# A change to a kernel

A Trainium2 kernel in raw Bass. Each change is traced through the code before it is run; then its result is given, and at the end why.

## The inputs

From the reference program:

~~~python
D_MODEL = 1024
BATCH = 1
SEQ = 256
DEPTH = 2
N_A_LAYERS = DEPTH // 2
N_B_LAYERS = DEPTH - N_A_LAYERS
S5_GROUP = 16
S5_GROUPS = D_MODEL // S5_GROUP
S5_STATE = 64
N_HEADS = 16
HEAD_DIM = D_MODEL // N_HEADS
MOBA_BLOCK = 256
MOBA_TOPK = 3
Q_CHUNK = 32
D_FF = 256 * ((8 * D_MODEL // 3 + 255) // 256)
EPS = 1e-6
NEG = -1e30
kernel_name = 'hybrid_s5_moba_macaron_yoco'
_drawn_inputs = setup_inputs
def setup_inputs(seed: int = 0) -> dict:
    key = jax.random.key(seed)
    ks = jax.random.split(key, 22)
    f32 = jnp.float32
    n_a, n_b = N_A_LAYERS, N_B_LAYERS
    G, P, GC = S5_GROUPS, S5_STATE, S5_GROUP
    def nrm(k, shape, scale):
        return jax.random.normal(k, shape, f32) * scale
    def gain(k, shape):
        return 1.0 + 0.02 * jax.random.normal(k, shape, f32)
    n_idx = jnp.arange(P, dtype=f32)
    return {
        'x': jax.random.normal(ks[0], (BATCH, SEQ, D_MODEL), f32),
        'ffn1_norm': gain(ks[1], (DEPTH, D_MODEL)),
        'ffn1_w_in': nrm(ks[2], (DEPTH, D_MODEL, 2 * D_FF), D_MODEL ** -0.5),
        'ffn1_w_out': nrm(ks[3], (DEPTH, D_FF, D_MODEL), D_FF ** -0.5),
        'mix_norm': gain(ks[4], (DEPTH, D_MODEL)),
        'ffn2_norm': gain(ks[5], (DEPTH, D_MODEL)),
        'ffn2_w_in': nrm(ks[6], (DEPTH, D_MODEL, 2 * D_FF), D_MODEL ** -0.5),
        'ffn2_w_out': nrm(ks[7], (DEPTH, D_FF, D_MODEL), D_FF ** -0.5),
        's5_a_re': -0.5 + 0.01 * jax.random.normal(ks[8], (n_a, G, P), f32),
        's5_a_im': math.pi * n_idx + 0.01 * jax.random.normal(ks[9], (n_a, G, P), f32),
        's5_b_re': nrm(ks[10], (n_a, G, P, GC), (2 * GC) ** -0.5),
        's5_b_im': nrm(ks[11], (n_a, G, P, GC), (2 * GC) ** -0.5),
        's5_c_re': nrm(ks[12], (n_a, G, GC, P), P ** -0.5),
        's5_c_im': nrm(ks[13], (n_a, G, GC, P), P ** -0.5),
        's5_d': nrm(ks[14], (n_a, D_MODEL), 1.0),
        's5_log_step': jax.random.uniform(ks[15], (n_a, G), f32, math.log(1e-3), math.log(1e-1)),
        's5_w_glu': nrm(ks[16], (n_a, D_MODEL, 2 * D_MODEL), D_MODEL ** -0.5),
        'kv_norm': gain(ks[17], (D_MODEL,)),
        'w_kv': nrm(ks[18], (D_MODEL, 2 * D_MODEL), D_MODEL ** -0.5),
        'w_q': nrm(ks[19], (n_b, D_MODEL, D_MODEL), D_MODEL ** -0.5),
        'w_o': nrm(ks[20], (n_b, D_MODEL, D_MODEL), D_MODEL ** -0.5),
        'final_norm': gain(ks[21], (D_MODEL,)),
    }
def setup_inputs(seed=0):
    import zlib
    import numpy as np
    out = dict(_drawn_inputs(seed))
    spreads = {}
    factors = {'ffn1_norm': 4.609,
     'mix_norm': 5.778,
     'ffn2_norm': 5.108,
     's5_a_re': 8.0,
     's5_b_re': 2.77,
     's5_b_im': 2.745,
     's5_c_re': 2.786,
     's5_c_im': 2.774,
     'kv_norm': 7.363,
     'final_norm': 2.751}
    for name, (base, spread) in spreads.items():
        noise = np.random.default_rng([zlib.crc32(name.encode()), seed]).standard_normal(out[name].shape)
        drawn = base * np.exp(spread * noise) if base else spread * noise
        out[name] = __import__('jax').numpy.asarray(drawn.astype(out[name].dtype))
    for name, factor in factors.items():
        out[name] = (out[name] * factor).astype(out[name].dtype)
    return out
~~~

## The kernel

This version passes the check below. Parts that the changes do not touch are left out, as marked.

~~~python
import math
from contextlib import ExitStack
import concourse.bass as bass
from concourse import mybir
ALU = mybir.AluOpType
ACT = mybir.ActivationFunctionType
F32 = mybir.dt.float32
F32R = mybir.dt.float32r
AX_X = mybir.AxisListType.X
P = 128
TOK = 256
TT = TOK // P
D = 1024
DT = D // P
FF = 2816
FT = FF // P
HEADS = 16
HD = D // HEADS
PAIRS = HEADS // 2
SW = P + TOK
EPS = 1e-6
S5_G, S5_J, S5_N = 64, 16, 64
GP = S5_G // 2
PPT = GP // DT
STEP = 4
CH = TOK // STEP
NB = 512
HB = NB // 2
KU = 2
UW = KU * NB
RAW = 6
WS = 4
LEAD = 3
SMALLS = 27
BD_STEPS = 11
NEG = -1e30
ROUND = 1.5 * 2.0 ** 23
TWO_PI = (6.28125, 0.0019350051879882812, 2.0 * math.pi - 6.28125 - 0.0019350051879882812)
PI_LOW = 3.1415925
PHASES = [
# ... lines 41 to 45 left out
WEIGHTS = ("in0", "out0", "glu", "in1", "out1", "k", "v", "in2", "out2", "q", "o", "in3", "out3")
X_OF = {2: [(2, 1)], 4: [(3, 0), (4, 1)], 8: [(5, 0)], 10: [(6, 0)]}
FINAL = 12
class Phase:
    def __init__(self, n, name, blocks, kt, xbuf):
        self.n, self.name, self.blocks, self.kt, self.xbuf = n, name, blocks, kt, xbuf
        self.upb = kt // KU
        self.units = blocks * self.upb
def plan():
    out, unit, block, drained, acts, hid, sq, xt, xs, kq = [], 0, 0, 0, 0, 0, 0, 0, 0, 0
# ... lines 56 to 58 left out
        p.drained0, p.kq0 = drained, kq
# ... lines 60 to 69 left out
def trunk(nc, io, out):
    phases = plan()
# ... lines 72 to 74 left out
    def sb(name, shape, dt=F32, where=None):
        return (where or ctx).enter_context(nc.sbuf_tensor(name, shape, dt))
    def sem(name):
        return ctx.enter_context(nc.semaphore(name))
    with ctx:
# ... lines 80 to 85 left out
        prod = sb("prod", [P, 2, TT, HB])
        act_out = sb("act_out", [P, TT, HB])
        ident = sb("ident", [P, P])
        gains = sb("gains", [P, 7, DT])
# ... lines 90 to 111 left out
            pr = sb("pr", [P, 2, 2, SW], F32, area)
            pt = sb("pt", [P, 2, 2, SW], F32, area)
        hid_hi = sb("hid_hi", [P, FT, TOK], F32R)
        hid_lo = sb("hid_lo", [P, FT, TOK], F32R)
# ... lines 116 to 133 left out
        q_sb = sb("q_sb", [P, DT, TOK])
        kq = sb("kq", [P, TT, NB])
        o_tok = sb("o_tok", [P, 2, TT, P])
        mn = sb("mn", [P, HEADS, TT])
        rsum = sb("rsum", [P, 2, 2 * TT])
        last_gain = sb("last_gain", [P, D])
        x_hi, x_lo = (x0_hi, x1_hi), (x0_lo, x1_lo)
        fin = sb("fin", [P, TT, D])
        ps = ctx.enter_context(nc.psum_tensor("ps", [P, 8, 512], F32))
        KT, TA, TB = 4, 6, 7
        HN_BANK = (4, 5, 6, 7)
        def bank(gb, tok):
            return 2 * ((gb + 1) % 2) + tok
        landed = [sem(f"landed{i}") for i in range(RAW)]
        hi_done = sem("hi_done")
        lo_done = sem("lo_done")
        unit_used = sem("unit_used")
        tok0_done = sem("tok0_done")
        drained = sem("drained")
        kq_drained = sem("kq_drained")
        act_ready = sem("act_ready")
        hid_turned = sem("hid_turned")
        hid_hi_done = sem("hid_hi_done")
        hid_ready = sem("hid_ready")
        x_in = [sem(f"x_in{c}") for c in range(DT // 2)]
        h_in = [sem(f"h_in{q}") for q in range(TT)]
# ... lines 160 to 165 left out
        h_turned = sem("h_turned")
        x_hi_done = sem("x_hi_done")
        x_ready = sem("x_ready")
        gain_in = sem("gain_in")
        s5_exp = sem("s5_exp")
# ... lines 171 to 188 left out
        kq_ready = sem("kq_ready")
# ... lines 190 to 206 left out
        bank_read = {}
# ... lines 208 to 222 left out
        turned = {nc_: i for i, nc_ in enumerate((n, c) for n in (2, 4, 8, 10) for c in range(DT // 2))}
        NORM = {0: 1, 5: 4, 6: 4, 7: 4, 3: 3, 9: 5, 11: 6}
# ... lines 225 to 227 left out
        def _(sp):
            def load(gu):
                p, v = units[gu]
                if gu >= RAW:
                    sp.wait_ge(lo_done, gu - RAW + 1)
                b, j = divmod(v, p.upb)
                sp.dma_start(raw[:, gu % RAW, :], io[WEIGHTS[p.n]][b, :, j * UW:j * UW + UW])\
                  .then_inc(landed[gu % RAW], 16)
            for c in range(DT // 2):
                sp.dma_start(xt[:, 2 * c:2 * c + 2, :], io["xt"][:, 2 * c:2 * c + 2, :])\
                  .then_inc(x_in[c], 16)
                load(c)
            for q in range(TT):
                sp.dma_start(h[:, q, :], io["x"][q, :, :]).then_inc(h_in[q], 16)
            for gu in range(DT // 2, len(units)):
                load(gu)
            for n in range(2):
                for q in range(TT):
                    cols = slice(NB * n, NB * n + NB)
                    sp.wait_ge(out_ready, TT * n + q + 1)
                    sp.dma_start(out[q, :, cols], fin[:, q, cols]).then_inc(out_sent, 16)
            sp.wait_ge(out_sent, 16 * 2 * TT)
        @block.gpsimd
        def _(pool):
            pool.memset(ident[:, :], 0.0).then_inc(pool_step, 1)
            pool.memset(mhalf[:, :], -0.5).then_inc(consts, 1)
            pool.wait_ge(pool_step, 1)
# ... lines 255 to 271 left out
            steps = [7]
            def link(ins):
                ins.then_inc(pool_step, 1)
                steps[0] += 1
                pool.wait_ge(pool_step, steps[0])
            def tt(o, a, b, op):
                link(pool.tensor_tensor(o, a, b, op))
            def ts(o, a, s1, s2, op0=ALU.mult, op1=ALU.add):
                link(pool.tensor_scalar(o, a, s1, s2, op0, op1))
            def inverse_rms(n):
                count, parts = sq_at[n]
                pool.wait_ge(sq_done, count)
                tt(ms[:, :], ss[:, :, 0], ss[:, :, 1], ALU.add)
                for c in range(2, parts):
                    tt(ms[:, :], ms[:, :], ss[:, :, c], ALU.add)
                ts(ms[:, :], ms[:, :], 1.0 / D, EPS)
                pool.tensor_tensor(rs[:, :], ms[:, :], mhalf[:, :], ALU.pow).then_inc(rs_ready, 1)
            (A_RE, A_IM, LS, DTM, XA, TH, KK, RR, COS, MAG, SIN, HALF, LR, LI, NR, DEN, FR, FI,
             T1, T2, PR, PI, QR, QI, MAG4, UR, UI) = range(27)
            def s(i):
                return sm[:, i, :]
            def cmul(o_r, o_i, a_r, a_i, b_r, b_i, t1, t2):
                tt(t1, a_r, b_r, ALU.mult)
                tt(t2, a_i, b_i, ALU.mult)
                tt(o_r, t1, t2, ALU.subtract)
                tt(t1, a_r, b_i, ALU.mult)
                tt(t2, a_i, b_r, ALU.mult)
                tt(o_i, t1, t2, ALU.add)
# ... lines 300 to 338 left out
            def wide(i):
                return s(i).unsqueeze(2).broadcast_to([P, GP, S5_J])
            def t(i):
                return tmp[:, i, :].rearrange("p (g j) -> p g j", j=S5_J)
# ... lines 343 to 358 left out
                def b(i):
                    return s(i).unsqueeze(2).broadcast_to([P, GP, w])
                def part(k):
                    a = tmp[:, 2 * k:2 * k + 2, :].rearrange("p a x -> p (a x)")[:, 0:GP * w]
                    return a.rearrange("p (g c) -> p g c", c=w)
# ... lines 364 to 369 left out
            made["s5"] = steps[0]
            pool.wait_ge(unit_used, phases[1].unit0 + phases[1].units)
            for d in range(DT):
                b = d % 2
# ... lines 374 to 406 left out
            inverse_rms(8)
            pool.wait_ge(unit_used, phases[8].unit0 + phases[8].units)
            for q0, c0, w in ((0, 0, P), (P, P, TOK)):
                pool.iota(dist[:, c0:c0 + w], [[1, w]], base=-q0, channel_multiplier=-1,
                          allow_small_or_imprecise_dtypes=True).then_inc(dist_ready, 1)
            pool.wait_ge(dist_ready, 2)
            for q0, c0, w in ((0, 0, P), (P, P, TOK)):
# ... lines 414 to 423 left out
        def _(act):
            act.dma_start(gains[:, :, :], io["gains"]).then_inc(par_in, 16)
            act.dma_start(skip[:, :], io["skip"]).then_inc(par_in, 16)
            act.dma_start(sm[:, 0, :], io["a_re"]).then_inc(s5_a_in, 16)
# ... lines 428 to 437 left out
            def split(gu):
                if gu >= len(units):
                    return
                act.wait_ge(landed[gu % RAW], 16 * (gu // RAW + 1))
                if gu >= WS:
                    act.wait_ge(unit_used, gu - WS + 1)
                act.activation(w_hi[:, gu % WS, :], raw[:, gu % RAW, :], ACT.Copy)\
                   .then_inc(hi_done, 1)
            def block_done(p, b, q):
                if q == 0:
                    act.wait_ge(tok0_done, p.block0 + b + 1)
                else:
                    act.wait_ge(unit_used, p.unit0 + (b + 1) * p.upb)
            def gate(p, b):
                for q in range(TT):
                    block_done(p, b, q)
                    if b == 0 and q == 0 and p.name == "in":
                        act.wait_ge(rs_ready, NORM[p.n])
                    if p.block0 + b > 0:
                        act.wait_ge(drained, p.drained0 + TT * (b - 1) + q + 1)
                    act.wait_ge(sq_done, tally["sq"])
                    if p.name == "in":
                        act.activation(act_out[:, q, :], ps[:, bank(p.block0 + b, q), 0:HB],
                                       ACT.Silu, scale=rs[:, q:q + 1]).then_inc(act_ready, 1)
                    else:
                        act.activation(act_out[:, q, :], ps[:, bank(p.block0 + b, q), HB:NB],
                                       ACT.Sigmoid).then_inc(act_ready, 1)
            def high_hidden(p, b):
                hb = p.hid0 + b
                act.wait_ge(hid_turned, hb + 1)
                act.activation(hid_hi[:, 2 * b:2 * b + 2, :].rearrange("p f x -> p (f x)"),
                               ps[:, KT + hb % 2, :], ACT.Copy).then_inc(hid_hi_done, 1)
            def squares(p, b, w):
                for q in range(TT):
                    act.wait_ge(drained, p.drained0 + TT * b + q + 1)
                    act.wait_ge(sq_done, tally["sq"])
                    tally["sq"] += 1
                    act.activation(act_out[:, q, :] if w == HB else
                                   act_out[:, :, :].rearrange("p q x -> p (q x)"),
                                   h[:, q, w * b:w * b + w], ACT.Square,
                                   accum_out=ss[:, q, b:b + 1]).then_inc(sq_done, 1)
            def high_x(n, c):
                act.wait_ge(h_turned, turned[n, c] + 1)
                for gain, buf in X_OF[n]:
                    for i in range(2):
                        d = 2 * c + i
                        act.activation(x_hi[buf][:, d, :],
                                       ps[:, TA + turned[n, c] % 2, i * TOK:i * TOK + TOK],
                                       ACT.Copy, scale=gains[:, gain, d:d + 1]).then_inc(x_hi_done, 1)
            def drain_kq(p, b):
                if b == 0:
                    act.wait_ge(rs_ready, NORM[p.n])
                for q in range(TT):
                    block_done(p, b, q)
                    if p.kq0 or b:
                        act.wait_ge(kq_turned, p.kq0 + TT * b)
                    act.activation(kq[:, q, :], ps[:, bank(p.block0 + b, q), :], ACT.Copy,
                                   scale=rs[:, q:q + 1]).then_inc(kq_drained, 1)
            def after(p, b, j):
                if p.name in ("in", "glu") and j == 0:
                    gate(p, b)
                if p.name == "in" and j == 2:
                    high_hidden(p, b)
                if p.name == "glu" and j == 1:
                    squares(p, b, HB)
                    high_x(p.n, b)
                if p.name in ("out", "o") and j == 0:
                    squares(p, b, NB)
                if p.n in (4, 8, 10) and j == 1:
                    for c in (2 * b, 2 * b + 1):
                        high_x(p.n, c)
                if p.name in ("k", "q") and j == 0:
                    drain_kq(p, b)
            def dense(n, chained=True):
                p = phases[n]
                for b in range(p.blocks):
                    for j in range(p.upb):
                        if b:
                            after(p, b - 1, j)
                        elif chained:
                            after(phases[n - 1], phases[n - 1].blocks - 1, j)
                        split(p.unit0 + b * p.upb + j + LEAD)
                        if n == 0 and b == 0 and j == 1:
                            s5_angles()
            def s5_angles():
                act.wait_ge(s5_small, 1)
                act.activation(sm[:, 9, :], sm[:, 4, :], ACT.Exp).then_inc(s5_exp, 1)
                act.activation(sm[:, 10, :], sm[:, 7, :], ACT.Sin).then_inc(s5_exp, 1)
                act.activation(sm[:, 11, :], sm[:, 7, :], ACT.Sin, scale=0.5).then_inc(s5_exp, 1)
            act.wait_ge(par_in, 32)
            for d in range(DT):
                if d % 2 == 0:
                    act.wait_ge(x_in[d // 2], 16)
                act.activation(x_hi[0][:, d, :], xt[:, d, :], ACT.Copy, scale=gains[:, 0, d:d + 1])\
                   .then_inc(x_hi_done, 1)
                if d == 1:
                    split(0)
# ... lines 535 to 551 left out
            def input_tile(d):
                act.wait_ge(hn_turned, d // 2 + 1)
                act.activation(u[:, d, :].rearrange("p (s c) -> p s c", c=CH),
                               ps[:, HN_BANK[d // 2], d % 2 * TOK:d % 2 * TOK + TOK]
                               .rearrange("p (c s) -> p s c", s=STEP),
                               ACT.Copy, scale=gains[:, 1, d:d + 1]).then_inc(u_ready, 1)
            def prep_copy(d):
                act.wait_ge(prep_done, d + 1)
                if d >= 2:
                    act.wait_ge(v_done, d - 1)
                for r, b in ((0, TA), (1, TB)):
                    act.activation(w2_t[:, d % 2, r, :, :].rearrange("p s x -> p (s x)"), ps[:, b, :],
                                   ACT.Copy).then_inc(prep_copied, 1)
            def k_copy(d):
                act.wait_ge(k_done, d + 1)
                if d >= 2:
                    act.wait_ge(y_done, d - 1)
                act.activation(k_t[:, d % 2, :, :].rearrange("p s x -> p (s x)"),
                               ps[:, TA, 0:P], ACT.Copy).then_inc(k_copied, 1)
            def gelu(d):
                act.wait_ge(y_done, d + 1)
                if d >= 2:
                    act.wait_ge(x_ready, DT + d - 1)
                act.activation(prod[:, 0, d % 2, :].rearrange("p (c s) -> p c s", s=STEP),
                               ps[:, 4 + d % 2, 0:TOK].rearrange("p (s c) -> p c s", c=CH),
                               ACT.Gelu_apprx_tanh).then_inc(z_ready, 1)
                act.wait_ge(z_ready, d + 1)
                act.activation(x_hi[0][:, d, :], prod[:, 0, d % 2, :], ACT.Copy).then_inc(x_hi_done, 1)
            prep_copy(0)
            for d in range(DT):
# ... lines 582 to 592 left out
            gelu(DT - 1)
            dense(2, False)
            dense(3)
            act.dma_start(last_gain[:, :], io["last_gain"].broadcast_to([P, D])).then_inc(gain_in, 16)
            for n in range(4, 10):
                dense(n)
            def exps(i):
                if i >= 2:
                    act.wait_ge(t_done, i - 1)
                for g in range(2):
                    for q, a, w in ((0, 0, P), (1, P, TOK)):
                        act.wait_ge(mn_ready, 4 * i + 2 * g + q + 1)
                        act.activation(pr[:, i % 2, g, a:a + w], sc[:, i % 2, g, a:a + w], ACT.Exp,
                                       scale=-1.0, bias=mn[:, 2 * i + g, q:q + 1]).then_inc(exp_done, 1)
            def pt_copy(i):
                act.wait_ge(t_done, i + 1)
                if i >= 2:
                    act.wait_ge(o_done, i - 1)
                for g in range(2):
                    act.activation(pt[:, i % 2, g, :], ps[:, 2 + g, 0:SW], ACT.Copy)\
                       .then_inc(pt_ready, 1)
            def high_o(i):
                act.wait_ge(o_turned, i + 1)
                act.activation(x_hi[1][:, i, :], ps[:, 5, 0:TOK], ACT.Copy).then_inc(x_hi_done, 1)
            exps(0)
            drain_kq(phases[9], 1)
            exps(1)
            for i in range(PAIRS + 2):
                if i < PAIRS:
                    pt_copy(i)
                if i + 2 < PAIRS:
                    exps(i + 2)
                if i >= 2:
                    high_o(i - 2)
            dense(10, False)
            dense(11)
            dense(12)
            squares(phases[12], 1, NB)
        @block.vector
        def _(dve):
            tally = {"x": 0, "step": 0}
            def link(ins):
                ins.then_inc(dve_step, 1)
                tally["step"] += 1
                dve.wait_ge(dve_step, tally["step"])
            def split(gu):
                if gu >= len(units):
                    return
                dve.wait_ge(hi_done, gu + 1)
                dve.tensor_tensor(w_lo[:, gu % WS, :], raw[:, gu % RAW, :],
                                  w_hi[:, gu % WS, :].bitcast(F32), ALU.subtract)\
                   .then_inc(lo_done, 1)
            def block_done(p, b, q):
                if q == 0:
                    dve.wait_ge(tok0_done, p.block0 + b + 1)
                else:
                    dve.wait_ge(unit_used, p.unit0 + (b + 1) * p.upb)
            def low_x(src, dst, d, gain=None):
                tally["x"] += 1
                dve.wait_ge(x_hi_done, tally["x"])
                if gain is None:
                    ins = dve.tensor_tensor(dst[1][:, d, :], src, dst[0][:, d, :].bitcast(F32),
                                            ALU.subtract)
                else:
                    ins = dve.scalar_tensor_tensor(dst[1][:, d, :], src, gains[:, gain, d:d + 1],
                                                   dst[0][:, d, :].bitcast(F32),
                                                   ALU.mult, ALU.subtract)
                ins.then_inc(x_ready, 1)
            def low_turned(n, c):
                dve.wait_ge(x_hi_done, tally["x"] + 2 * len(X_OF[n]))
                for gain, buf in X_OF[n]:
                    for i in range(2):
                        low_x(ps[:, TA + turned[n, c] % 2, i * TOK:i * TOK + TOK],
                              (x_hi[buf], x_lo[buf]), 2 * c + i, gain)
            def gated(p, b):
                for q in range(TT):
                    dve.wait_ge(act_ready, p.acts0 + TT * b + q + 1)
                    gb = p.block0 + b
                    if p.name == "in":
                        hb = p.hid0 + b
                        if hb >= 2:
                            dve.wait_ge(hid_turned, hb - 1)
                        dve.scalar_tensor_tensor(prod[:, hb % 2, q, :], ps[:, bank(gb, q), HB:NB],
                                                 rs[:, q:q + 1], act_out[:, q, :],
                                                 ALU.mult, ALU.mult).then_inc(drained, 1)
                    else:
                        cols = slice(HB * b, HB * b + HB)
                        link(dve.tensor_tensor(prod[:, 0, q, :], ps[:, bank(gb, q), 0:HB],
                                               act_out[:, q, :], ALU.mult))
                        dve.tensor_tensor(h[:, q, cols], h[:, q, cols], prod[:, 0, q, :], ALU.add)\
                           .then_inc(drained, 1)
            def low_hidden(p, b):
                hb = p.hid0 + b
                dve.wait_ge(hid_hi_done, hb + 1)
                dve.tensor_tensor(hid_lo[:, 2 * b:2 * b + 2, :].rearrange("p f x -> p (f x)"),
                                  ps[:, KT + hb % 2, :],
                                  hid_hi[:, 2 * b:2 * b + 2, :].rearrange("p f x -> p (f x)")
                                  .bitcast(F32), ALU.subtract).then_inc(hid_ready, 1)
            def residual(p, b):
                for q in range(TT):
                    block_done(p, b, q)
                    cols = slice(NB * b, NB * b + NB)
                    dve.scalar_tensor_tensor(h[:, q, cols], ps[:, bank(p.block0 + b, q), :],
                                             0.5 if p.name == "out" else 1.0, h[:, q, cols],
                                             ALU.mult, ALU.add).then_inc(drained, 1)
            def values(p, b):
                if b == 0:
                    dve.wait_ge(rs_ready, NORM[p.n])
                for q in range(TT):
                    block_done(p, b, q)
                    dve.tensor_scalar(v_sb[:, q, HEADS // 2 * b:HEADS // 2 * (b + 1), 0:HD],
                                      ps[:, bank(p.block0 + b, q), :]
                                      .rearrange("p (n x) -> p n x", x=HD),
                                      rs[:, q:q + 1], None, ALU.mult).then_inc(drained, 1)
            def turned_kq(p, b):
                for c in range(2):
                    t = p.kq0 + 2 * b + c
                    d = 4 * b + 2 * c
                    dve.wait_ge(kq_turned, t + 1)
                    dst = (k_sb if p.name == "k" else q_sb)[:, d:d + 2, :]
                    dve.tensor_scalar(dst.rearrange("p f x -> p (f x)"), ps[:, KT + c, :],
                                      1.0 if p.name == "k" else HD ** -0.5, None, ALU.mult)\
                       .then_inc(kq_ready, 1)
            def after(p, b, j):
                if p.name in ("in", "glu") and j == 0:
                    gated(p, b)
                if p.name == "in" and j == 2:
                    low_hidden(p, b)
                if p.name == "glu" and j == 1:
                    low_turned(p.n, b)
                if p.name in ("out", "o") and j == 0:
                    residual(p, b)
                if p.n in (4, 8, 10) and j == 1:
                    for c in (2 * b, 2 * b + 1):
                        low_turned(p.n, c)
                if p.name == "v" and j == 0:
                    values(p, b)
                if p.name in ("k", "q") and j == 1:
                    turned_kq(p, b)
            def score_banks(i):
                return (0, 1) if i % 2 else (6, 7)
            def bias_min(i):
                dve.wait_ge(s_done, i + 1)
# ... lines 736 to 738 left out
                for g in range(2):
                    n = 2 * i + g
                    for q, a, w in ((0, 0, P), (1, P, TOK)):
                        dve.tensor_tensor_reduce(out=sc[:, i % 2, g, a:a + w],
# ... lines 743 to 745 left out
                                                 accum_out=mn[:, n, q:q + 1]).then_inc(mn_ready, 1)
            def dense(n, chained=True):
                p = phases[n]
                for b in range(p.blocks):
                    for j in range(p.upb):
                        if b:
                            after(p, b - 1, j)
                        elif chained:
                            after(phases[n - 1], phases[n - 1].blocks - 1, j)
                        split(p.unit0 + b * p.upb + j + LEAD)
                        if n == 9 and b == 1 and j == 3:
                            bias_min(0)
# ... lines 758 to 771 left out
            for c in range(2):
                for q in range(TT):
                    dve.tensor_scalar(hn[:, q, NB * c:NB * c + NB], h[:, q, NB * c:NB * c + NB],
                                      rs[:, q:q + 1], None, ALU.mult).then_inc(hn_ready, 1)
            def table(t, d):
                return t[:, PPT * d:PPT * d + PPT, :].unsqueeze(2).broadcast_to([P, PPT, 2, CH])
            def wait_steps(n):
                tally["step"] += n
                dve.wait_ge(dve_step, tally["step"])
            def scan_tile(d):
# ... lines 782 to 792 left out
                dve.tensor_tensor(rot_in[:, :, 1, :], rot_a[:, :, 1, :], rot_b[:, :, 0, :],
                                  ALU.subtract).then_inc(dve_step, 1)
                wait_steps(2)
                dve.wait_ge(bd_ready, BD_STEPS * (d + 1))
# ... lines 797 to 808 left out
                dve.tensor_tensor(states[:, b, :, 0, :], rot_a[:, :, 0, :], rot_b[:, :, 1, :],
                                  ALU.subtract).then_inc(st_ready, 1)
                dve.tensor_tensor(states[:, b, :, 1, :], rot_a[:, :, 1, :], rot_b[:, :, 0, :],
                                  ALU.add).then_inc(st_ready, 1)
            def add_skip(d):
                dve.wait_ge(k_copied, d + 1)
                dve.scalar_tensor_tensor(k_t[:, d % 2, 0, :], eye[:, :], skip[:, d:d + 1],
                                         k_t[:, d % 2, 0, :], ALU.mult, ALU.add).then_inc(k_ready, 1)
            for d in range(DT + 2):
# ... lines 818 to 822 left out
                if d >= 2:
                    low_x(prod[:, 0, d % 2, :], (x_hi[0], x_lo[0]), d - 2)
            dense(2, False)
            for n in range(3, 10):
                dense(n)
            def normalise(i):
                dve.wait_ge(o_done, i + 1)
                if i >= 2:
                    dve.wait_ge(o_turned, i - 1)
                o = ps[:, 4, 0:2 * TT * (HD + 1)].rearrange("p (x c) -> p x c", c=HD + 1)
                link(dve.reciprocal(rsum[:, i % 2, :].unsqueeze(2), o[:, :, HD:HD + 1]))
                dve.tensor_tensor(o_tok[:, i % 2, :, :].rearrange("p q (g c) -> p (q g) c", g=2),
                                  o[:, :, 0:HD],
                                  rsum[:, i % 2, :].unsqueeze(2).broadcast_to([P, 2 * TT, HD]),
                                  ALU.mult).then_inc(o_ready, 1)
            bias_min(1)
            turned_kq(phases[9], 1)
            for i in range(PAIRS + 2):
                if i + 2 < PAIRS:
                    bias_min(i + 2)
                if 1 <= i <= PAIRS:
                    normalise(i - 1)
                if i >= 2:
                    low_x(ps[:, 5, 0:TOK], (x_hi[1], x_lo[1]), i - 2)
            dense(10, False)
            dense(11)
            dense(12)
            residual(phases[12], 1)
            dve.wait_ge(gain_in, 16)
            dve.wait_ge(rs_ready, 7)
            for n in range(2):
                for q in range(TT):
                    cols = slice(NB * n, NB * n + NB)
                    dve.scalar_tensor_tensor(fin[:, q, cols], h[:, q, cols], rs[:, q:q + 1],
                                             last_gain[:, cols], ALU.mult, ALU.mult)\
                       .then_inc(out_ready, 1)
        @block.tensor
        def _(pe):
            def mm(o, w, x, start, stop):
                return pe.matmul(o, w, x, start=start, stop=stop, skip_group_check=True)
            def turn_hidden(p, b):
                hb = p.hid0 + b
                pe.wait_ge(drained, p.drained0 + TT * (b + 1))
                if hb >= 2:
                    pe.wait_ge(hid_ready, hb - 1)
                if p.n == 7 and b < 2:
                    pe.wait_ge(kq_ready, 4)
                for f in range(2):
                    for q in range(TT):
                        last = pe.transpose(ps[:, KT + hb % 2, f * TOK + q * P:f * TOK + q * P + P],
                                            prod[:, hb % 2, q, f * P:f * P + P], ident[:, :])
                last.then_inc(hid_turned, 1)
            def turn_h(p, c):
                t = turned[p.n, c]
                if c >= 2 or p.n != 2:
                    before = (p.n, c - 2) if c >= 2 else ({4: 2, 8: 4, 10: 8}[p.n], c + 2)
                    pe.wait_ge(x_ready, bank_read[before])
                for i in range(2):
                    for q in range(TT):
                        d = 2 * c + i
                        last = pe.transpose(ps[:, TA + t % 2, i * TOK + q * P:i * TOK + q * P + P],
                                            h[:, q, d * P:d * P + P], ident[:, :])
                last.then_inc(h_turned, 1)
            def turn_kq(p, b):
                pe.wait_ge(kq_drained, p.kq0 + TT * (b + 1))
                for c in range(2):
                    t = p.kq0 + 2 * b + c
                    if t >= 2:
                        pe.wait_ge(kq_ready, t - 1)
                    for i in range(2):
                        for q in range(TT):
                            a = (2 * c + i) * P
                            last = pe.transpose(ps[:, KT + c, i * TOK + q * P:i * TOK + q * P + P],
                                                kq[:, q, a:a + P], ident[:, :])
                    last.then_inc(kq_turned, 1)
            def after(p, b, j):
                if p.name == "in" and j == 1:
                    turn_hidden(p, b)
                if p.name == "glu" and j == 0:
                    pe.wait_ge(drained, p.drained0 + TT * (b + 1))
                    turn_h(p, b)
                if p.n in (4, 8, 10) and j == 0:
                    pe.wait_ge(drained, p.drained0 + TT * (b + 1))
                    for c in (2 * b, 2 * b + 1):
                        turn_h(p, c)
                if p.name in ("k", "q") and j == 0:
                    turn_kq(p, b)
            def unit(p, b, j):
                gu = p.unit0 + b * p.upb + j
                gb = p.block0 + b
                hi, lo = (hid_hi, hid_lo) if p.name == "out" else (x_hi[p.xbuf], x_lo[p.xbuf])
                pe.wait_ge(lo_done, gu + 1)
                if p.name == "out" and b == 0:
                    pe.wait_ge(hid_ready, phases[p.n - 1].hid0 + j + 1)
                for q in range(TT):
                    if j == 0 and gb >= 2:
                        before, c = blocks[gb - 2]
                        if before.name in ("k", "q"):
                            pe.wait_ge(kq_drained, before.kq0 + TT * c + q + 1)
                        else:
                            pe.wait_ge(drained, before.drained0 + TT * c + q + 1)
                    o = ps[:, bank(gb, q), :]
                    for i in range(KU):
                        k = KU * j + i
                        if b == 0 and q == 0 and p.name not in ("out", "v"):
                            pe.wait_ge(x_ready, x_at[p.n, k])
                        x, xl = hi[:, k, q * P:q * P + P], lo[:, k, q * P:q * P + P]
                        a = slice(i * NB, i * NB + NB)
                        mm(o, x, w_hi[:, gu % WS, a], k == 0, False)
                        mm(o, x, w_lo[:, gu % WS, a], False, False)
                        last = mm(o, xl, w_hi[:, gu % WS, a], False, k == p.kt - 1)
                    if q == 0 and j == p.upb - 1:
                        last.then_inc(tok0_done, 1)
                last.then_inc(unit_used, 1)
            def dense(n, chained=True):
                p = phases[n]
                for b in range(p.blocks):
                    for j in range(p.upb):
                        unit(p, b, j)
                        if b:
                            after(p, b - 1, j)
                        elif chained:
                            after(phases[n - 1], phases[n - 1].blocks - 1, j)
                        if n == 9 and b == 1 and j >= 2:
                            scores(j - 2)
            def scores(i):
                pe.wait_ge(kq_ready, 4 + i // 2 + 1)
                if i == 1:
                    pe.wait_ge(kq_drained, phases[9].kq0 + TT)
                if i >= 2:
                    pe.wait_ge(mn_ready, 4 * (i - 1))
                for q, a, w in ((0, 0, P), (1, P, TOK)):
                    for g in range(2):
                        rows = slice(HD * g, HD * g + HD)
                        last = mm(ps[:, ((0, 1) if i % 2 else (6, 7))[g], a:a + w],
                                  q_sb[rows, i, q * P:q * P + P], k_sb[rows, i, 0:w], True, True)
                last.then_inc(s_done, 1)
            pe.wait_ge(consts, 2)
            dense(0, False)
            dense(1)
            def prepare(d):
# ... lines 964 to 970 left out
                for r, at in ((0, TA), (1, TB)):
                    for t in range(STEP):
                        last = pe.transpose(ps[:, at, t * P:t * P + P],
                                            w2_bd[:, b, r, t, :, :].rearrange("p g j -> p (g j)"),
                                            ident[:, :])
                last.then_inc(prep_done, 1)
            def prepare_k(d):
                b = d % 2
# ... lines 979 to 982 left out
                for g in range(PPT):
                    rows = slice(32 * g, 32 * g + 32)
                    for r in range(2):
                        last = mm(ps[rows, TA, 0:P], w2_bd[:, b, r, STEP - 1, g, :],
                                  c_bd[:, d % 3, r, g, 0:STEP, :].rearrange("p t j -> p (t j)"),
                                  r == 0, r == 1)
                last.then_inc(k_done, 1)
            def chunk_inputs(d):
                pe.wait_ge(prep_copied, 2 * d + 2)
                pe.wait_ge(u_ready, d + 1)
                if d >= 1:
                    pe.wait_ge(v_read, d)
                for r in range(2):
                    for t in range(STEP):
                        for g in range(PPT):
                            rows = slice(32 * g, 32 * g + 32)
                            last = mm(ps[:, g, r * CH:r * CH + CH], w2_t[rows, d % 2, r, t, :],
                                      u[rows, d, t * CH:t * CH + CH], t == 0, t == STEP - 1)
                last.then_inc(v_done, 1)
            def outputs(d):
                b = d % 2
# ... lines 1004 to 1014 left out
                for t in range(STEP):
                    for r in range(2):
                        for g in range(PPT):
                            rows = slice(32 * g, 32 * g + 32)
                            last = mm(ps[rows, 4 + b, t * CH + 1:t * CH + CH],
                                      c_bd[:, d % 3, r, g, t + 1, :],
                                      states[:, b, g, r, 0:CH - 1], False, r == 1)
                last.then_inc(y_done, 1)
            prepare(0)
            for d in range(DT):
# ... lines 1025 to 1031 left out
                if d % 2:
                    last.then_inc(hn_turned, 1)
            chunk_inputs(0)
            prepare_k(0)
            prepare(1)
            prepare_k(1)
            for d in range(DT):
# ... lines 1039 to 1042 left out
                outputs(d)
                if d + 2 < DT:
                    prepare_k(d + 2)
            dense(2, False)
            for n in range(3, 10):
                dense(n)
            def turn_probs(i):
                pe.wait_ge(exp_done, 4 * (i + 1))
                if i == 0:
                    pe.wait_ge(kq_drained, phases[9].kq0 + 2 * TT)
                else:
                    pe.wait_ge(pt_ready, 2 * i)
                for g in range(2):
                    for a in range(3):
                        last = pe.transpose(ps[:, 2 + g, a * P:a * P + P],
                                            pr[:, i % 2, g, a * P:a * P + P], ident[:, :])
                last.then_inc(t_done, 1)
            def head_output(i):
                pe.wait_ge(pt_ready, 2 * (i + 1))
                if i == 0:
                    pe.wait_ge(kq_ready, 8)
                    pe.wait_ge(v_ones, 1)
                else:
                    pe.wait_ge(o_ready, i)
                for g in range(2):
                    for q in range(TT):
                        a = (2 * q + g) * (HD + 1)
                        for c in range(q + 1):
                            last = mm(ps[:, 4, a:a + HD + 1], pt[:, i % 2, g, (q + c) * P:(q + c + 1) * P],
                                      v_sb[:, c, 2 * i + g, :], c == 0, c == q)
                last.then_inc(o_done, 1)
            def turn_output(i):
                pe.wait_ge(o_ready, i + 1)
                if i == 0:
                    pe.wait_ge(kq_ready, 8)
                else:
                    pe.wait_ge(x_ready, x_at[10, i - 1])
                for q in range(TT):
                    last = pe.transpose(ps[:, 5, q * P:q * P + P], o_tok[:, i % 2, q, :], ident[:, :])
                last.then_inc(o_turned, 1)
            turn_kq(phases[9], 1)
            for i in range(PAIRS + 2):
                if i + 2 < PAIRS:
                    scores(i + 2)
                if i < PAIRS:
                    turn_probs(i)
                if 1 <= i <= PAIRS:
                    head_output(i - 1)
                if i >= 2:
                    turn_output(i - 2)
            dense(10, False)
            dense(11)
            dense(12)
def kernel(**inputs):
# ... lines 1097 to 1100 left out
    x = {k: _np.asarray(v) for k, v in inputs.items()}
    def stream(w, halves):
        r, c = w.shape
        if halves:
            w = w.reshape(r // P, P, 2, c // NB, HB).transpose(3, 1, 0, 2, 4)
        else:
            w = w.reshape(r // P, P, c // NB, NB).transpose(2, 1, 0, 3)
        return _np.ascontiguousarray(w.reshape(w.shape[0], P, -1))
    def tiles(v):
        return _np.ascontiguousarray(_np.moveaxis(v.reshape(v.shape[:-1] + (DT, P)), -1, 0))
    def states(v):
        v = v.reshape((GP, 2 * S5_N) + v.shape[2:])
        return _np.ascontiguousarray(_np.moveaxis(v, 1, 0).reshape(P, -1))
# ... lines 1114 to 1116 left out
        "gains": tiles(_np.stack([x["ffn1_norm"][0], x["mix_norm"][0], x["ffn2_norm"][0],
                                  x["kv_norm"], x["ffn1_norm"][1], x["mix_norm"][1],
                                  x["ffn2_norm"][1]])),
# ... lines 1120 to 1134 left out
    io = {k: nc.dram_tensor(f"in_{k}", a.shape, _mybir.dt.from_np(a.dtype), kind="ExternalInput").ap()
          for k, a in arrays.items()}
    out = nc.dram_tensor("out_x", (TT, P, D), F32, kind="ExternalOutput").ap()
# ... lines 1138 to 1142 left out
~~~

## The check

Each version is built for the chip and then run in the instruction-level simulator with its race detector on. The run must end, and the outputs must be finite and agree with the reference within bounds. A version can fail by a data race, a semaphore race, a deadlock, NaN or inf, wrong values, a read of memory that it has not written, or a refusal by the build. The simulator fills memory that was never written with NaN and refuses most reads of bytes that still belong to an earlier tile.

## Change 1, to the kernel above

~~~diff
--- before.py
+++ after.py
@@ -8,6 +8,7 @@
 F32R = mybir.dt.float32r
 AX_X = mybir.AxisListType.X
 P = 128
+HP = P // 2
 TOK = 256
 TT = TOK // P
 D = 1024
@@ -144,6 +145,10 @@
         HN_BANK = (4, 5, 6, 7)
         def bank(gb, tok):
             return 2 * ((gb + 1) % 2) + tok
+        def halves(a):
+            return a.rearrange("p (b h x) -> p b h x", h=2, x=HP)
+        def turned_halves(at, col, w):
+            return ps[:, at:at + 2, col:col + w].rearrange("p h (b x) -> p b h x", x=HP)
         landed = [sem(f"landed{i}") for i in range(RAW)]
         hi_done = sem("hi_done")
         lo_done = sem("lo_done")
@@ -465,8 +470,9 @@
             def high_hidden(p, b):
                 hb = p.hid0 + b
                 act.wait_ge(hid_turned, hb + 1)
-                act.activation(hid_hi[:, 2 * b:2 * b + 2, :].rearrange("p f x -> p (f x)"),
-                               ps[:, KT + hb % 2, :], ACT.Copy).then_inc(hid_hi_done, 1)
+                act.activation(halves(hid_hi[:, 2 * b:2 * b + 2, :].rearrange("p f x -> p (f x)")),
+                               turned_halves(KT, HB * (hb % 2), HB), ACT.Copy)\
+                   .then_inc(hid_hi_done, 1)
             def squares(p, b, w):
                 for q in range(TT):
                     act.wait_ge(drained, p.drained0 + TT * b + q + 1)
@@ -481,8 +487,8 @@
                 for gain, buf in X_OF[n]:
                     for i in range(2):
                         d = 2 * c + i
-                        act.activation(x_hi[buf][:, d, :],
-                                       ps[:, TA + turned[n, c] % 2, i * TOK:i * TOK + TOK],
+                        act.activation(halves(x_hi[buf][:, d, :]),
+                                       turned_halves(TA, HB * (turned[n, c] % 2) + P * i, P),
                                        ACT.Copy, scale=gains[:, gain, d:d + 1]).then_inc(x_hi_done, 1)
             def drain_kq(p, b):
                 if b == 0:
@@ -609,11 +615,12 @@
                 if i >= 2:
                     act.wait_ge(o_done, i - 1)
                 for g in range(2):
-                    act.activation(pt[:, i % 2, g, :], ps[:, 2 + g, 0:SW], ACT.Copy)\
+                    act.activation(halves(pt[:, i % 2, g, :]), turned_halves(2, SW // 2 * g, SW // 2),
+                                   ACT.Copy)\
                        .then_inc(pt_ready, 1)
             def high_o(i):
                 act.wait_ge(o_turned, i + 1)
-                act.activation(x_hi[1][:, i, :], ps[:, 5, 0:TOK], ACT.Copy).then_inc(x_hi_done, 1)
+                act.activation(halves(x_hi[1][:, i, :]), turned_halves(4, NB - P, P), ACT.Copy).then_inc(x_hi_done, 1)
             exps(0)
             drain_kq(phases[9], 1)
             exps(1)
@@ -647,23 +654,24 @@
                     dve.wait_ge(tok0_done, p.block0 + b + 1)
                 else:
                     dve.wait_ge(unit_used, p.unit0 + (b + 1) * p.upb)
-            def low_x(src, dst, d, gain=None):
+            def low_x(src, dst, d, gain=None, by_halves=False):
                 tally["x"] += 1
                 dve.wait_ge(x_hi_done, tally["x"])
+                lo, hi = dst[1][:, d, :], dst[0][:, d, :].bitcast(F32)
+                if by_halves:
+                    lo, hi = halves(lo), halves(hi)
                 if gain is None:
-                    ins = dve.tensor_tensor(dst[1][:, d, :], src, dst[0][:, d, :].bitcast(F32),
-                                            ALU.subtract)
+                    ins = dve.tensor_tensor(lo, src, hi, ALU.subtract)
                 else:
-                    ins = dve.scalar_tensor_tensor(dst[1][:, d, :], src, gains[:, gain, d:d + 1],
-                                                   dst[0][:, d, :].bitcast(F32),
+                    ins = dve.scalar_tensor_tensor(lo, src, gains[:, gain, d:d + 1], hi,
                                                    ALU.mult, ALU.subtract)
                 ins.then_inc(x_ready, 1)
             def low_turned(n, c):
                 dve.wait_ge(x_hi_done, tally["x"] + 2 * len(X_OF[n]))
                 for gain, buf in X_OF[n]:
                     for i in range(2):
-                        low_x(ps[:, TA + turned[n, c] % 2, i * TOK:i * TOK + TOK],
-                              (x_hi[buf], x_lo[buf]), 2 * c + i, gain)
+                        low_x(turned_halves(TA, HB * (turned[n, c] % 2) + P * i, P),
+                              (x_hi[buf], x_lo[buf]), 2 * c + i, gain, True)
             def gated(p, b):
                 for q in range(TT):
                     dve.wait_ge(act_ready, p.acts0 + TT * b + q + 1)
@@ -684,10 +692,10 @@
             def low_hidden(p, b):
                 hb = p.hid0 + b
                 dve.wait_ge(hid_hi_done, hb + 1)
-                dve.tensor_tensor(hid_lo[:, 2 * b:2 * b + 2, :].rearrange("p f x -> p (f x)"),
-                                  ps[:, KT + hb % 2, :],
-                                  hid_hi[:, 2 * b:2 * b + 2, :].rearrange("p f x -> p (f x)")
-                                  .bitcast(F32), ALU.subtract).then_inc(hid_ready, 1)
+                dve.tensor_tensor(halves(hid_lo[:, 2 * b:2 * b + 2, :].rearrange("p f x -> p (f x)")),
+                                  turned_halves(KT, HB * (hb % 2), HB),
+                                  halves(hid_hi[:, 2 * b:2 * b + 2, :].rearrange("p f x -> p (f x)")
+                                         .bitcast(F32)), ALU.subtract).then_inc(hid_ready, 1)
             def residual(p, b):
                 for q in range(TT):
                     block_done(p, b, q)
@@ -710,7 +718,8 @@
                     d = 4 * b + 2 * c
                     dve.wait_ge(kq_turned, t + 1)
                     dst = (k_sb if p.name == "k" else q_sb)[:, d:d + 2, :]
-                    dve.tensor_scalar(dst.rearrange("p f x -> p (f x)"), ps[:, KT + c, :],
+                    dve.tensor_scalar(halves(dst.rearrange("p f x -> p (f x)")),
+                                      turned_halves(KT, HB * c, HB),
                                       1.0 if p.name == "k" else HD ** -0.5, None, ALU.mult)\
                        .then_inc(kq_ready, 1)
             def after(p, b, j):
@@ -843,7 +852,7 @@
                 if 1 <= i <= PAIRS:
                     normalise(i - 1)
                 if i >= 2:
-                    low_x(ps[:, 5, 0:TOK], (x_hi[1], x_lo[1]), i - 2)
+                    low_x(turned_halves(4, NB - P, P), (x_hi[1], x_lo[1]), i - 2, None, True)
             dense(10, False)
             dense(11)
             dense(12)
@@ -860,6 +869,14 @@
         def _(pe):
             def mm(o, w, x, start, stop):
                 return pe.matmul(o, w, x, start=start, stop=stop, skip_group_check=True)
+            def turn(at, col, src):
+                for r in range(2):
+                    rows = slice(HP * r, HP * r + HP)
+                    for c in range(2):
+                        cols = slice(HP * c, HP * c + HP)
+                        last = pe.transpose(ps[cols, at + r, col:col + HP], src[rows, cols],
+                                            ident[rows, rows])
+                return last
             def turn_hidden(p, b):
                 hb = p.hid0 + b
                 pe.wait_ge(drained, p.drained0 + TT * (b + 1))
@@ -869,8 +886,8 @@
                     pe.wait_ge(kq_ready, 4)
                 for f in range(2):
                     for q in range(TT):
-                        last = pe.transpose(ps[:, KT + hb % 2, f * TOK + q * P:f * TOK + q * P + P],
-                                            prod[:, hb % 2, q, f * P:f * P + P], ident[:, :])
+                        last = turn(KT, HB * (hb % 2) + (2 * f + q) * HP,
+                                    prod[:, hb % 2, q, f * P:f * P + P])
                 last.then_inc(hid_turned, 1)
             def turn_h(p, c):
                 t = turned[p.n, c]
@@ -880,8 +897,7 @@
                 for i in range(2):
                     for q in range(TT):
                         d = 2 * c + i
-                        last = pe.transpose(ps[:, TA + t % 2, i * TOK + q * P:i * TOK + q * P + P],
-                                            h[:, q, d * P:d * P + P], ident[:, :])
+                        last = turn(TA, HB * (t % 2) + (2 * i + q) * HP, h[:, q, d * P:d * P + P])
                 last.then_inc(h_turned, 1)
             def turn_kq(p, b):
                 pe.wait_ge(kq_drained, p.kq0 + TT * (b + 1))
@@ -892,8 +908,7 @@
                     for i in range(2):
                         for q in range(TT):
                             a = (2 * c + i) * P
-                            last = pe.transpose(ps[:, KT + c, i * TOK + q * P:i * TOK + q * P + P],
-                                                kq[:, q, a:a + P], ident[:, :])
+                            last = turn(KT, HB * c + (2 * i + q) * HP, kq[:, q, a:a + P])
                     last.then_inc(kq_turned, 1)
             def after(p, b, j):
                 if p.name == "in" and j == 1:
@@ -1054,8 +1069,7 @@
                     pe.wait_ge(pt_ready, 2 * i)
                 for g in range(2):
                     for a in range(3):
-                        last = pe.transpose(ps[:, 2 + g, a * P:a * P + P],
-                                            pr[:, i % 2, g, a * P:a * P + P], ident[:, :])
+                        last = turn(2, SW // 2 * g + a * HP, pr[:, i % 2, g, a * P:a * P + P])
                 last.then_inc(t_done, 1)
             def head_output(i):
                 pe.wait_ge(pt_ready, 2 * (i + 1))
@@ -1078,7 +1092,7 @@
                 else:
                     pe.wait_ge(x_ready, x_at[10, i - 1])
                 for q in range(TT):
-                    last = pe.transpose(ps[:, 5, q * P:q * P + P], o_tok[:, i % 2, q, :], ident[:, :])
+                    last = turn(4, NB - P + q * HP, o_tok[:, i % 2, q, :])
                 last.then_inc(o_turned, 1)
             turn_kq(phases[9], 1)
             for i in range(PAIRS + 2):
~~~

### Trace

1. The hunks, in diff order.
   - `HP = 64`, with helpers `halves` (SBUF view p,b,h,x) and `turned_halves` (PSUM view over two adjacent banks).
   - ACT `high_hidden`: reads banks 4 and 5, columns `HB*(hb%2)` for 256, instead of one bank `KT + hb%2`.
   - ACT `high_x`: reads banks 6 and 7, columns `256*(t%2)+128*i` for 128.
   - ACT `pt_copy`: banks 2 and 3, columns `192*g` for 192. `high_o`: banks 4 and 5, columns 384:512.
   - DVE `low_x`, `low_turned`, `low_hidden`, `turned_kq` and the attention `low_x`: the same two-bank views.
   - PE `turn`: four 64x64 transposes per 128x128 block. `turn_hidden`, `turn_h`, `turn_kq`, `turn_probs` and `turn_output` use it.
   - No wait, increment or semaphore is changed in any hunk.

2. Layout of `turn`: does each element land where the readers expect it? `ps[cols, at + r, col:col + HP]` receives the transpose of `src[rows, cols]`, so output partition 64c+y, bank at+r, column col+x holds src[64r+x, 64c+y]. For hidden, col is `256*(hb%2) + (2f+q)*64`, so block b = 2f+q. The view "p h (b x) -> p b h x" gives b, h=r, x. The destination flat index is b*128 + h*64 + x = f*256 + q*128 + 64r + x, which is the old order. For `turn_probs`, a is 0..2 and col is 192g + 64a, ending at 384, inside a 512-column bank. For `turn_output`, col is 384 + 64q, ending at 512. Values agree.

3. Are the operands legal? Starts are partitions 0 and 64, with 64 rows and 64 columns, all F32. `ident[rows, rows]` starts at the same partition as `src[rows, cols]`, and that diagonal block is an identity. The output partition start 0 or 64 is the column tile. The Trainium skill's PSUM page forbids two row tiles writing one bank at once; r=0 goes to bank `at` and r=1 to `at+1`, so two row tiles never share a bank within a `turn`. The views step partitions only in dim 0. The two-bank PSUM reads stay in the same partition, at a bank step of 512 elements. Nothing illegal appears.

4. The price of that split is that buffers which alternated by bank now share both banks and alternate by column half. The same PSUM page says that TensorE writing and ScalarE or VectorE reading one bank and quadrant at once collide, disjoint columns included. So each old two-deep wait must be retested at bank level.

5. Hidden, block b: may `turn_hidden(b)` write banks 4 and 5 while b-1 is read? Its wait on `hid_ready` is only `hb - 1`, covering hb-2. It also has `pe.wait_ge(drained, p.drained0 + TT * (b + 1))`. That count comes from DVE `gated(p, b)`, issued at j=0 of block b+1, after `low_hidden(p, b-1)` at j=2 of block b. VectorE is strict FIFO by the skill's TensorE page, and `low_hidden` waited on `hid_hi_done`, so ACT's read came before it. For b=5: low_hidden(4), then gated(5), then drained, then turn_hidden(5). Closed by the `drained` wait and that order.

6. glu, n=2: one `turn_h` per block, after `drained` of block b. On DVE `low_turned(2, b-1)` at j=1 of block b precedes `gated(b)` at j=0 of block b+1, and `low_turned` waits for both ACT reads through `x_hi_done`. The same chain closes c=1, 2, 3.

7. Phases 4, 8, 10: PE runs `for c in (2 * b, 2 * b + 1): turn_h(p, c)` at j=0, back to back. Take n=4, b=0. turned[4,0]=4 and turned[4,1]=5. turn_h(4,0) writes banks 6 and 7, columns 0:256, and its last of 16 transposes raises `h_turned` to 5. turn_h(4,1) then writes banks 6 and 7, columns 256:512. Its only wait is `x_ready >= bank_read[(2, 3)]`, a count from the previous turning phase. Meanwhile ACT `high_x(4, 0)` waits `h_turned >= 5` and reads `turned_halves(6, 0, 128)`, banks 6 and 7.

   Is there anything between ACT's read and PE's second group? ACT first does `squares(4, 0, NB)` and a `split`, which may delay it, but neither waits for turn_h(4,1): `h_turned >= 6` is waited for only by high_x(4,1). PE waits for nothing that high_x(4,0) raises. The pair is unordered in both directions, on the same banks and all quadrants. Before the change t=4 used bank 6 and t=5 bank 7, so this pair was disjoint.

   For b=1, turn_h(4,2) waits `x_ready` for (4,0); at that moment (4,1) may still be read by ACT or DVE, yet `drained` of block 1 follows low_turned(4,1) on DVE, which orders it. turn_h(4,3) against high_x(4,2) is again open.

8. k and q: `turn_kq` loops c=0, 1, both now in banks 4 and 5. For kq0=0, b=0: c=0 raises `kq_turned` to 1. For c=1, t=1, so `if t >= 2` is false and PE writes columns 256:512 at once. DVE `turned_kq` waits `kq_turned >= 1` and reads banks 4 and 5, columns 0:256. This is unordered too. For t=3 the wait is `kq_ready >= 2`, which covers t=0 and 1 only, not t=2's read.

9. Probabilities: both g groups are written before the single `t_done`, and `pt_copy` waits for it. turn_probs(i+1) waits `pt_ready >= 2(i+1)`, both copies of pair i. Banks 2 and 3 close.

10. Attention output: turn_output(i) moved from bank 5 to banks 4 and 5, and bank 4 also holds `head_output`, columns 0:260. At loop i=4, PE issues head_output(3), which raises `o_done` to 4, then turn_output(2). DVE normalise(3) waits `o_done >= 4` and `o_turned >= 2`, so turn_output(1) only, and reads bank 4. turn_output(2) has waits `o_ready >= 3` and `x_ready` for pair 1; nothing orders it with normalise(3). A third open pair.

11. Do start flags spoil values in bank 4? head_output's accumulation group ends in PE order before any transpose begins there, so the bits cause no loss.

12. Does the kernel order same-bank accesses elsewhere? `low_turned` opens with a wait on all of the ACT reads, `tally["x"] + 2 * len(X_OF[n])`, before DVE touches the same bank, though reads alone would not alter data. Bank ordering is therefore something this code keeps, and the changed pairs break it.

13. Forecast. The build should accept the operands, the layouts give correct values, and no wait count changes, so a deadlock is not expected. The open faults are the bank overlaps of steps 7, 8 and 10; in execution order the first is turn_h(4,1) writing banks 6 and 7 beside high_x(4,0)'s read. The byte ranges are disjoint, so the remaining doubt is whether bank granularity and actual overlap are judged. A PSUM bank conflict is expected.

Verdict before the run: it fails with a data race (chance of passing: 8 in 100).

### Result

The version was refused by the build.

~~~text
AssertionError: scalar_tensor_tensor: in0 lowers to [[4096, 128], [64, 2], [512, 2], [1, 64]], which has 3 free dimensions of more than one element; the compiler back end takes at most two besides the partition dimension (contiguous dimensions merge: slice or rearrange the operand so that they do, or issue one scalar_tensor_tensor per outer index) (the compiler back end: "ScalarTensorTensor instruction requires 2D or 3D inputs")
  line 761, in dense: after(p, b - 1, j)
  line 731, in after: low_turned(p.n, b)
  line 673, in low_turned: low_x(turned_halves(TA, HB * (turned[n, c] % 2) + P * i, P),
  line 666, in low_x: ins = dve.scalar_tensor_tensor(lo, src, gains[:, gain, d:d + 1], hi,
~~~

## Trying a fix

The build refuses the `scalar_tensor_tensor` in `low_x`, reached from `low_turned(2, b)`. Its `in0` is `turned_halves(..., P)`: beside the partition step, two column blocks 64 apart, two banks 512 apart and 64 elements. These cannot merge, so three free dimensions meet a limit of two; trace step 3 missed that limit. The DVE source argument in `low_turned` set it off. Fixing one half leaves two dimensions, so two instructions must cover both banks while `x_ready` still rises once, after both. `low_hidden` was accepted earlier with three. Steps 7, 8 and 10 found unordered accesses to shared banks, which this refusal hid; `head_output` also overwrites bank 4 while an earlier turned pair is read. Waits for the preceding readers supply that order and keep the 64x64 transposes.

~~~diff
--- before.py
+++ after.py
@@ -664,6 +664,12 @@
                     ins = dve.tensor_tensor(lo, src, hi, ALU.subtract)
                 else:
-                    ins = dve.scalar_tensor_tensor(lo, src, gains[:, gain, d:d + 1], hi,
-                                                   ALU.mult, ALU.subtract)
+                    parts = [(lo, src, hi)]
+                    if by_halves:
+                        parts = [(lo[:, :, r, :], src[:, :, r, :], hi[:, :, r, :]) for r in range(2)]
+                    for k, (o, a, s) in enumerate(parts):
+                        if k:
+                            link(ins)
+                        ins = dve.scalar_tensor_tensor(o, a, gains[:, gain, d:d + 1], s,
+                                                       ALU.mult, ALU.subtract)
                 ins.then_inc(x_ready, 1)
             def low_turned(n, c):
@@ -892,6 +898,6 @@
             def turn_h(p, c):
                 t = turned[p.n, c]
-                if c >= 2 or p.n != 2:
-                    before = (p.n, c - 2) if c >= 2 else ({4: 2, 8: 4, 10: 8}[p.n], c + 2)
+                if c or p.n != 2:
+                    before = (p.n, c - 1) if c else ({4: 2, 8: 4, 10: 8}[p.n], DT // 2 - 1)
                     pe.wait_ge(x_ready, bank_read[before])
                 for i in range(2):
@@ -904,6 +910,6 @@
                 for c in range(2):
                     t = p.kq0 + 2 * b + c
-                    if t >= 2:
-                        pe.wait_ge(kq_ready, t - 1)
+                    if t:
+                        pe.wait_ge(kq_ready, t)
                     for i in range(2):
                         for q in range(TT):
@@ -1079,4 +1085,6 @@
                 else:
                     pe.wait_ge(o_ready, i)
+                if i >= 2:
+                    pe.wait_ge(x_ready, x_at[10, i - 2])
                 for g in range(2):
                     for q in range(TT):
@@ -1087,5 +1095,5 @@
                 last.then_inc(o_done, 1)
             def turn_output(i):
-                pe.wait_ge(o_ready, i + 1)
+                pe.wait_ge(o_ready, min(i + 2, PAIRS))
                 if i == 0:
                     pe.wait_ge(kq_ready, 8)
~~~

Each gained half has two free dimensions. `link` completes the first before the second, whose `x_ready` increment keeps the old count. The new PE waits name readers that need no later PE work, so no cycle is expected. Risks are a similar limit on `tensor_scalar` in `turned_kq`, a missing `bank_read` entry for phase 10, likely filled for every turn, and a tile rule for transposes crossing from row half to column half. These leave moderate doubt. Chance of passing: 77 in 100.

The patched version was refused by the build.

~~~text
DOES NOT COMPILE: (Matmult: I-4699)Source Kernel "kernel:"File "kernel.py",line 883 [INTERNAL_ERROR] [NCC_IBIR151] PSUM partition on transpose matrix multiplication outputs must be 0, got partition 64 instead!
[cut]
~~~

### A second try, on top of the first

The first try cleared the `scalar_tensor_tensor` refusal; another fault that it hid now shows. The back end rejects instruction I-4699, a transpose whose PSUM output starts at partition 64, where it demands 0. The log is cut after that. In `turn`, `cols` runs over 0:64 and 64:128 and selects the output partitions, so every `c == 1` transpose breaks the rule at each of the five callers; trace step 3 wrongly allowed it. The column split `ps[cols, ...]` set it off. The row split `r`, with its own bank `at + r`, does not need it. A repair must transpose `src[rows, :]`, 64 rows by 128 columns, into all 128 partitions from 0. Element (64r+x, y) still lands at partition y, bank `at + r`, column `col + x`, so the readers stay unchanged.

~~~diff
--- before.py
+++ after.py
@@ -879,8 +879,6 @@
                 for r in range(2):
                     rows = slice(HP * r, HP * r + HP)
-                    for c in range(2):
-                        cols = slice(HP * c, HP * c + HP)
-                        last = pe.transpose(ps[cols, at + r, col:col + HP], src[rows, cols],
-                                            ident[rows, rows])
+                    last = pe.transpose(ps[:, at + r, col:col + HP], src[rows, :],
+                                        ident[rows, rows])
                 return last
             def turn_hidden(p, b):
~~~

Every output of `turn` now starts at partition 0, and each row half still writes its own bank, so layout, wait counts and bank order stand. The second half still reads its operands from partition 64, as the `scores` matmuls do, though a transpose from there has not yet been seen to pass. That input rule and the run itself, including the new waits, are the remaining risks. Chance of passing: 77 in 100.

The patched version passed the check.

The build now accepts both operand forms, and the check passes. That confirms the gain split and row-only transposes together, though the patched version was not run on a chip. The first try guessed at left-out lines that `bank_read` has the entry for phase 10; the build bears it out. It also counted the dimensions of a half loosely: with the half fixed, the PSUM view merges into one run of 128 elements, and only the SBUF operands keep two free dimensions. The patch cures both refusals. It gives up the column split and some overlap of turning with reading. No run tested the new waits alone, and the one between `glu` groups repeats step 6's order.

## Why change 1 failed

Two build rules decide the case, and each comes from a message. `scalar_tensor_tensor` takes at most two free dimensions of more than one element. The PSUM output of an F32 TensorE transpose must start at partition 0.

Before the change every one of these transposes wrote `ps[:, ...]`, from partition 0. Each gained read took one contiguous run of a single bank.

On a chip. The build refuses this version, so no program exists and nothing reaches a chip.

The trace in hindsight. Step 3 failed: "Nothing illegal appears." It checked start partitions, row tiles and the bank step, but never wrote out the view's step and count list per instruction, and step 13 then assumed "The build should accept the operands". `low_x` with a gain is the one user among the changed reads that goes through `scalar_tensor_tensor`, so its limit had to be checked separately. Step 3 also took an output start of 0 or 64 as legal because it names a column tile. That holds for the matmuls of `outputs`, which write `ps[rows, ...]`, but a transpose has a stricter rule.

The bank overlaps of steps 7, 8 and 10 follow from the printed waits, but no run shows them: the build stopped first, and the patched version already had the added waits. Step 10 also missed the reverse pair, in which the next `head_output` writes bank 4 while an earlier turned pair is read. The verdict was right that the version fails, but ranking these runtime faults ahead of operand legality made it name the wrong failure. Step 12's aside that "reads alone would not alter data" is also unsafe: the PSUM page cited in step 3 counts reads by two engines of one bank and quadrant as a collision, and the colliding readers mostly get wrong data. The trace listed no such pair, yet the printed waits leave two kinds open: for instance, `high_x(4, 1)` can read banks 6 and 7 while `low_turned(4, 0)` still reads them, and `high_o(2)` can read bank 4 beside `normalise(3)`. The added waits order both.

To carry over. When a change turns an operand into a multi-bank rearranged view, write its merged step and count list and compare it with the free-dimension limit of each instruction that takes it: here `scalar_tensor_tensor` was refused three, while the `tensor_tensor` of `low_hidden` was built with such a view. When a change splits a transpose, check its output's start partition by the transpose's own rule, not the matmul's.
